# A change to a kernel

A Trainium2 kernel in Tile. Each change is traced through the code before it is run; then its result is given, and at the end why.

## The inputs

From the reference program:

~~~python
D_MODEL = 1024
BATCH = 1
SEQ = 256
DEPTH = 1
ATT_HEADS = 8
ATT_KV_HEADS = 2
ATT_HEAD_DIM = 64
ATT_GROUP = ATT_HEADS // ATT_KV_HEADS
WINDOW = 128
BLOCK = 128
ML_HEADS = 4
ML_HEAD_DIM = 128
ML_CHUNK = 64
CONV_WIDTH = 4
MEM_LEN = 256
X_HEADS = 4
X_HEAD_DIM = 128
N_GROUPS = 4
EXPERTS_PER_GROUP = 8
N_EXPERTS = N_GROUPS * EXPERTS_PER_GROUP
TOP_K = 2
D_EXPERT = 512
MOE_BLOCK = 128
EPS = 1e-6
ATT_Q = ATT_HEADS * ATT_HEAD_DIM
ATT_KV = ATT_KV_HEADS * ATT_HEAD_DIM
ML_W = ML_HEADS * ML_HEAD_DIM
MIX_WIDTH = ATT_Q + ML_W
IN_SPLITS = [ATT_Q, ATT_KV, ATT_KV, 2 * ML_W, ML_W, ML_W, 2 * ML_HEADS]
IN_COLS = sum(IN_SPLITS)
IN_OFFSETS = [int(v) for v in np.cumsum(IN_SPLITS)[:-1]]
DEPTH_2 = 2
N_MIXERS = 4
D_FF = 2816
REL_BUCKETS = 32
REL_MAX_DIST = 2048
REL_HEADS = 8
A_HEADS = 8
A_HEAD_DIM = D_MODEL // A_HEADS
IDX_HEADS = 8
IDX_DIM = 64
TOPK_MAX = 256
Q_BLOCK = 128
A_IN = 3 * D_MODEL + IDX_HEADS * IDX_DIM + IDX_DIM + IDX_HEADS
B_CHUNK = 128
B_GROUPS = 8
def setup_inputs(seed=0):
    out = dict(first_inputs(seed))
    for name, value in second_inputs(seed + 1).items():
        if name != "x":
            out[name + "_2"] = value
    return out
def setup_inputs(seed=0):
    import zlib
    import numpy as np
    out = dict(_drawn_inputs(seed))
    spreads = {}
    factors = {'norm_cross': 8.0,
     'norm_mem': 4.162,
     'b_router_group': 16.131,
     'b_router_expert': 4.452,
     'b_b_in_2': 4.06,
     'b_ln_g_2': 3.416,
     'b_ln_b_2': 8.0,
     'norm_ffn': 3.106,
     'b_b_sp_2': 3.334}
    for name, (base, spread) in spreads.items():
        noise = np.random.default_rng([zlib.crc32(name.encode()), seed]).standard_normal(out[name].shape)
        drawn = base * np.exp(spread * noise) if base else spread * noise
        out[name] = __import__('jax').numpy.asarray(drawn.astype(out[name].dtype))
    for name, factor in factors.items():
        out[name] = (out[name] * factor).astype(out[name].dtype)
    return out
~~~

## The kernel

This version passes the check below. Parts that the changes do not touch are left out, as marked.

~~~python
import math
from contextlib import ExitStack
import numpy as np
import concourse.bass as bass
import concourse.tile as tile
from concourse import mybir
F32 = mybir.dt.float32
F32R = mybir.dt.float32r
I32 = mybir.dt.int32
AF = mybir.ActivationFunctionType
ALU = mybir.AluOpType
AX = mybir.AxisListType
PSUM = bass.MemoryType.PSUM
DRAM = bass.MemoryType.DRAM
P = 128
S = 256
NT = 2
D = 1024
KD = 8
# ... lines 20 to 27 left out
NE = 32
DE = 512
CAP = 42
EPB = 3
NB = (NE + EPB - 1) // EPB
# ... lines 33 to 101 left out
def weight_plan(io, stages):
# ... lines 103 to 106 left out
        for kp in range(2):
# ... lines 108 to 116 left out
    def o(w, K):
        starts.update(range(len(plan), len(plan) + FINE_O))
        for half in range(2):
            for k0 in range(0, K, 4):
                kk = min(4, K - k0)
# ... lines 122 to 127 left out
    for s in stages:
# ... lines 129 to 144 left out
        elif s == "moe":
            first = len(plan)
# ... lines 147 to 178 left out
class Net:
    def __init__(self, ctx, tc, io, plan):
        self.tc, self.nc, self.io = tc, tc.nc, io
# ... lines 182 to 184 left out
        self.nrm, self.nxt, self.after = None, None, None
        plan, self.starts, self.experts = plan
        self.plan, self.at, self.prepared, self.fetched, self.raws, self.done = plan, 0, 0, 0, {}, {}
        self.cp = ctx.enter_context(tc.tile_pool(name="cst", bufs=1))
        self.rawp, self.live = [ctx.enter_context(tc.tile_pool(name="raw", bufs=R_RAW))], [0, 0]
        self.whp = ctx.enter_context(tc.tile_pool(name="wh", bufs=R_W))
        self.wlp = ctx.enter_context(tc.tile_pool(name="wl", bufs=R_W))
        self.xtp = ctx.enter_context(tc.tile_pool(name="xt", bufs=1))
        self.sm = ctx.enter_context(tc.tile_pool(name="sm", bufs=2))
# ... lines 194 to 225 left out
    def ptr(self):
        return self.ps.tile([P, 512], F32, name=self.n("ptr"), tag="tr", bufs=2)
    def pmi(self):
        return self.ps.tile([P, 512], F32, name=self.n("pmi"), tag="mi", bufs=2)
    def t(self, pool, shape, tag, bufs=1, dt=F32):
        return pool.tile(list(shape), dt, name=self.n(tag), tag=tag, bufs=bufs)
    def bcast(self, dst, row):
        self.nc.gpsimd.dma_start(dst, bass.AP(tensor=row.tensor, offset=row.offset,
                                              ap=[[0, P]] + [list(a) for a in row.ap]))
    def fetch(self, i):
        kk, n, parts, _ = self.plan[i]
        q = 0 if self.live[0] < R_RAW else 1
        self.live[q] += 1
        raw = self.rawp[q].tile([P, 2048], F32, name=self.n("raw"), tag="raw")
        r = raw[:, :kk * n].rearrange("p (k n) -> p k n", k=kk)
        for src, off, cols in parts:
            self.nc.sync.dma_start(r[:, :, off:off + cols], src.rearrange("(k p) n -> p k n", p=P))
        self.raws[i] = q, r
    def prepare(self, i):
        kk, n, _, pair = self.plan[i]
        q, raw = self.raws.pop(i)
        self.live[q] -= 1
        hi = self.whp.tile([P, 2048], F32R, name=self.n("wh"), tag="wh")
        lo = self.wlp.tile([P, 2048], F32R, name=self.n("wl"), tag="wl")
# ... lines 250 to 265 left out
    def piece(self, kk, n):
        i = self.at
        self.at += 1
        assert self.plan[i][:2] == (kk, n), (i, self.plan[i][:2], kk, n)
        self.ahead(i)
        return self.done.pop(i)
# ... lines 272 to 283 left out
    def mm3(self, ps, ah, al, bh, bl, start, stop):
        mm = self.nc.tensor.matmul
        mm(ps, ah, bh, start=start, stop=False)
        mm(ps, ah, bl, start=False, stop=False)
        mm(ps, al, bh, start=False, stop=stop)
    def split(self, hi, lo, src):
        self.nc.scalar.copy(hi, src)
        self.nc.vector.tensor_tensor(lo, src, hi.bitcast(F32), ALU.subtract)
    def rsqrt(self, v):
        nc = self.nc
        sh = list(v.shape)
        def tl(tag, dt=F32):
            return self.sm.tile(sh, dt, name=self.n(tag), tag=tag, bufs=2)
# ... lines 297 to 310 left out
        o = self.sm.tile(sh, F32, name=self.n("rs_o"), tag="rs_o", bufs=3)
        nc.vector.scalar_tensor_tensor(o, q, 1.5 * 0.375, y, op0=ALU.add, op1=ALU.mult)
        return o
    def stats(self, x, ss, col, w=512):
        for t in range(NT):
            junk = self.sm.tile([P, 512], F32, name=self.n("junk"), tag="junk", bufs=1)
            self.nc.scalar.activation(junk[:, :w], x[:, t], AF.Square, accum_out=ss[:, t, col:col + 1])
    def rstd(self, ss, n, ncol=2):
        nc = self.nc
        v = self.sm.tile([P, NT], F32, name=self.n("rv"), tag="rv", bufs=2)
        if ncol == 2:
            nc.vector.tensor_tensor(v, ss[:, :, 0], ss[:, :, 1], ALU.add)
            src = v
        else:
            src = ss[:, :, 0]
        nc.vector.tensor_scalar(v, src, 1.0 / n, EPS, op0=ALU.mult, op1=ALU.add)
        return self.rsqrt(v)
    def transp(self, src, k0, hi, lo, d0, nk, g=None):
        nc = self.nc
        for k in range(nk):
            pt = self.ptr()[:, :S]
            for t in range(NT):
                nc.tensor.transpose(pt[:, t * P:(t + 1) * P], src[:, t, (k0 + k) * P:(k0 + k + 1) * P], self.ident)
            if g is None:
                self.split(hi[:, d0 + k], lo[:, d0 + k], pt)
            else:
                gc = self.g(g[0], g[1], k) if isinstance(g, tuple) else g[:, k:k + 1]
                nc.scalar.activation(hi[:, d0 + k], pt, AF.Copy, scale=gc)
                nc.vector.scalar_tensor_tensor(lo[:, d0 + k], pt, gc, hi[:, d0 + k].bitcast(F32),
                                               op0=ALU.mult, op1=ALU.subtract)
    def xt(self, pool=None, bufs=1):
        pool = pool or self.xtp
        return (pool.tile([P, KD, S], F32R, name=self.n("xh"), tag="xh", bufs=bufs),
                pool.tile([P, KD, S], F32R, name=self.n("xl"), tag="xl", bufs=bufs))
    def b8(self, pool):
        return pool.tile([P, 2048], F32, name=self.n("b8"), tag="b8", bufs=4)
    def b4(self, pool, n=1024):
        return pool.tile([P, 1024], F32, name=self.n("b4"), tag="b4", bufs=8)[:, :n]
    def norm_half(self, half):
        name, off = self.nxt
        if half == 0:
            self.nrm = self.xt() + (self.t(self.sm, [P, NT, 2], "ss", 2),)
        hi, lo, ss = self.nrm
        k0 = half * 4
        if name == "norm_ffn":
            xT = hi.bitcast(F32)
            for k in range(k0, k0 + 4):
                pt = self.ptr()[:, :S]
                for t in range(NT):
                    self.nc.tensor.transpose(pt[:, t * P:(t + 1) * P], self.x[:, t, k * P:(k + 1) * P], self.ident)
                if k % 2 == 0:
                    self.nc.scalar.activation(xT[:, k], pt, AF.Copy, scale=self.g(name, 0, k))
# ... lines 363 to 368 left out
        else:
            self.transp(self.x, k0, hi, lo, k0, 4, (name, off + k0))
        self.stats(self.x[:, :, half * 512:half * 512 + 512], ss, half)
        if half == 1:
            self.nrm = (hi, lo, self.rstd(ss, D))
    def norm_T(self, name, off):
        if self.nrm is None:
            self.nxt = (name, off)
            for half in range(2):
                self.norm_half(half)
        assert self.nxt == (name, off)
        out, self.nrm, self.nxt = self.nrm, None, self.after
        return out
    def rows_of(self, pool, rstd):
        nc = self.nc
        dg = self.t(pool, [P, NT, P], "rdg")
        for t in range(NT):
            nc.vector.tensor_scalar(dg[:, t], self.ident, rstd[:, t:t + 1], None, op0=ALU.mult)
        pr = self.pmi()[:, :S]
        nc.tensor.matmul(pr, self.ones, dg.rearrange("p t s -> p (t s)"), start=True, stop=True)
# ... lines 389 to 413 stand in the diff
        nc.vector.tensor_tensor(v, v, r1, ALU.mult)
        nc.vector.tensor_tensor(v, v, r1, ALU.mult)
        nc.vector.tensor_scalar(v, v, 1.0 / D, EPS, op0=ALU.mult, op1=ALU.add)
# ... lines 417 to 426 stand in the diff
        for kp in range(2):
            wh, wl = self.piece(4, n)
            for k in range(4):
                kk = kp * 4 + k
                for t in range(NT):
                    tt = slice(t * P, t * P + P)
                    self.mm3(acc[t][:, :n], xt[0][:, kk, tt], xt[1][:, kk, tt], wh[:, k], wl[:, k],
                             kk == 0, kk == KD - 1)
            if mid and kp == 0:
# ... lines 436 to 438 left out
    def projB(self, xt, evac, n=256):
        wh, wl = self.piece(KD, n)
        for j in range(n // P):
            cs = slice(j * P, j * P + P)
            ps = self.acc()[:, :S]
            for k in range(KD):
                self.mm3(ps, wh[:, k, cs], wl[:, k, cs], xt[0][:, k], xt[1][:, k], k == 0, k == KD - 1)
            evac(j, ps)
    def outproj(self, hi, lo, K, scale, mid=None, end=None):
        nc = self.nc
        for half in range(2):
            cs = slice(half * 512, half * 512 + 512)
            acc = [self.acc() for _ in range(NT)]
            def step(k, t, wh, wl):
                tt = slice(t * P, t * P + P)
                self.mm3(acc[t], hi[:, k, tt], lo[:, k, tt], wh, wl, k == 0, k == K - 1)
            def add(t):
                nc.vector.scalar_tensor_tensor(self.x[:, t, cs], acc[t], scale, self.x[:, t, cs],
                                               op0=ALU.mult, op1=ALU.add)
            stop = K
            if end and half == 1:
                stop = 4 * (-(-K // 4) - R_W)
            for k0 in range(0, stop, 4):
                kk = min(4, K - k0)
                wh, wl = self.piece(kk, 512)
                for k in range(kk):
                    for t in range(NT):
                        step(k0 + k, t, wh[:, k], wl[:, k])
                    if half == 0 and mid and k0 + k == 3:
                        mid()
                    if half == 1 and self.nxt and k0 + k == max(K // 2 - 1, 2):
                        self.norm_half(0)
            if stop < K:
                w = [self.piece(min(4, K - k0), 512) for k0 in range(stop, K, 4)]
                for t in range(NT):
                    for k in range(stop, K):
                        wh, wl = w[(k - stop) // 4]
                        step(k, t, wh[:, k % 4], wl[:, k % 4])
                    add(t)
                    end(half, t)
            else:
                for t in range(NT):
                    add(t)
                    if end:
                        end(half, t)
        if self.nxt:
            self.norm_half(1)
    def final_norm(self, pool, row, out):
        nc = self.nc
        gb = self.t(pool, [P, D], "gb")
        self.bcast(gb, row)
        y = self.t(pool, [P, NT, D], "y")
        ss = self.t(self.sm, [P, NT, 2], "ss", 2)
        def end(half, t):
            cs = slice(half * 512, half * 512 + 512)
            junk = self.sm.tile([P, 512], F32, name=self.n("junk"), tag="junk", bufs=1)
            nc.scalar.activation(junk, self.x[:, t, cs], AF.Square, accum_out=ss[:, t, half:half + 1])
            nc.vector.tensor_tensor(y[:, t, cs], self.x[:, t, cs], gb[:, cs], ALU.mult)
            if half == 0:
                return
            v = self.t(self.sm, [P, 1], "fv", 2)
            nc.vector.tensor_tensor(v, ss[:, t, 0:1], ss[:, t, 1:2], ALU.add)
            nc.vector.tensor_scalar(v, v, 1.0 / D, EPS, op0=ALU.mult, op1=ALU.add)
            r = self.rsqrt(v)
            nc.scalar.activation(y[:, t, 0:512], y[:, t, 0:512], AF.Copy, scale=r)
            nc.vector.tensor_scalar(y[:, t, 512:], y[:, t, 512:], r, None, op0=ALU.mult)
            nc.scalar.dma_start(out[t * P:(t + 1) * P, 0:512], y[:, t, 0:512])
            nc.sync.dma_start(out[t * P:(t + 1) * P, 512:], y[:, t, 512:])
# ... lines 507 to 513 stand in the diff
            hlo = self.t(pool, [P, KF, S], "hlo", 1, F32R)
            rel = self.rel_rows(pool, dp) if dp else None
            turn = None
            for jt in range(DFF // 256):
                if jt == 3 and rel:
                    rel()
                hn = self.t(pool, [P, NT, 256], "hn", 2)
                def evac(t, ps):
                    sg = self.t(pool, [P, 256], "sg", 2)
                    nc.scalar.activation(sg, ps[:, :256], AF.Silu, scale=rstd[:, t:t + 1])
                    nc.vector.scalar_tensor_tensor(hn[:, t], ps[:, 256:], rstd[:, t:t + 1], sg,
                                                   op0=ALU.mult, op1=ALU.mult)
                self.projA((hi, lo), 512, evac, turn)
                def turn(hn=hn, jt=jt):
                    pt = self.ptr()
# ... lines 529 to 534 left out
            self.outproj(hhi, hlo, KF, 0.5, turn, self.final_norm(pool, *last) if last else None)
    def mix(self):
        nc, io = self.nc, self.io
        with self.tc.tile_pool(name="mix", bufs=1) as pool:
            hi, lo, rstd = self.norm_T("norm_mix", 0)
            xt = (hi, lo)
            rB = self.rows_of(pool, rstd)
# ... lines 542 to 545 left out
            nc.vector.tensor_scalar(r8, rstd, 0.125, None, op0=ALU.mult)
# ... lines 547 to 549 left out
            for b in range(2):
                self.projB(xt, lambda j, ps, b=b: nc.scalar.copy(qT[:, 2 * b + j], ps))
# ... lines 552 to 556 left out
            self.projB(xt, evkv)
# ... lines 558 to 560 left out
            pv = self.ptr()
            for t in range(NT):
                nc.tensor.transpose(pv[:, t * P:(t + 1) * P], vT[:, t * P:(t + 1) * P], self.ident)
            for t in range(NT):
                nc.scalar.activation(va[:, t], pv[:, t * P:(t + 1) * P], AF.Copy, scale=rstd[:, t:t + 1])
# ... lines 566 to 568 left out
            ssa = self.t(self.sm, [P, NT, 2], "ss", 2)
            self.stats(att, ssa, 0)
            ra = self.rstd(ssa, 512, 1)
# ... lines 572 to 574 left out
            self.projB(xt, lambda j, ps: nc.scalar.copy(gT, ps), n=P)
            gt = self.t(pool, [P, NT, 8], "gt")
            gp = self.ptr()[:, :S].rearrange("p (t n) -> p t n", t=NT)
            for t in range(NT):
                nc.tensor.transpose(gp[:, t], gT[:, t * P:(t + 1) * P], self.ident)
            for t in range(NT):
                nc.vector.scalar_tensor_tensor(gt[:, t], gp[:, t, P - 8:], rstd[:, t:t + 1], self.bg, op0=ALU.mult,
# ... lines 582 to 584 left out
            for b in range(4):
                self.projB(xt, lambda j, ps, b=b: nc.vector.tensor_tensor(xp[:, 2 * b + j], ps, rB, ALU.mult))
            ssm = self.t(self.sm, [P, NT, 2], "ss", 2)
            for half in range(2):
                self.stats(m[:, :, half * 512:half * 512 + 512], ssm, half)
            rm = self.rstd(ssm, D)
            for t in range(NT):
                nc.vector.tensor_scalar(m[:, t], m[:, t], rm[:, t:t + 1], None, op0=ALU.mult)
            self.memT = self.xt(self.keep)
            self.transp(m, 0, self.memT[0], self.memT[1], 0, KD, ("norm_mem", 0))
            ml = self.mlstm_gates(pool, gt)
            for c in range(8):
                cv = self.t(pool, [P, S], "cv", 2)
                nc.scalar.activation(cv, xp[:, c], AF.Identity, scale=self.g("conv_w", 24, c),
# ... lines 599 to 604 left out
                nc.scalar.activation(th, cv, AF.Tanh, scale=0.5)
# ... lines 606 to 609 left out
            self.projA(xt, 512, lambda t, ps: nc.scalar.activation(vm[:, t], ps, AF.Copy, scale=rstd[:, t:t + 1]))
            hr = self.t(pool, [P, NT], "hr")
            nc.vector.tensor_scalar(hr, rstd, 0.5, None, op0=ALU.mult)
            self.projA(xt, 512, lambda t, ps: nc.scalar.activation(so[:, t], ps, AF.Tanh, scale=hr[:, t:t + 1]))
# ... lines 614 to 670 left out
    def mlstm_gates(self, pool, gt):
# ... lines 672 to 678 left out
        nc.scalar.activation(e, e, AF.Exp, scale=-1.0)
# ... lines 680 to 722 left out
        nc.scalar.activation(em, em, AF.Exp, scale=-1.0)
# ... lines 724 to 742 left out
    def mlstm_out(self, pool, ml, vm, so):
# ... lines 744 to 765 left out
        for b in range(NT):
            sq = self.t(self.sm, [P, 512], "junk", 1)
# ... lines 768 to 776 left out
    def cross(self):
        nc, io = self.nc, self.io
        hi, lo, rstd = self.norm_T("norm_cross", 0)
        with self.tc.tile_pool(name="cross", bufs=1) as pool:
            qT = self.t(pool, [P, 4, S], "xq")
            for b in range(2):
                self.projB((hi, lo), lambda j, ps, b=b: nc.vector.tensor_copy(qT[:, 2 * b + j], ps))
            sc = self.t(pool, [P, NT], "xsc")
            nc.vector.tensor_scalar(sc, rstd, 1.0 / math.sqrt(128.0), None, op0=ALU.mult)
# ... lines 786 to 791 left out
            for t in range(NT):
# ... lines 793 to 795 left out
                for h0 in range(0, 4, 2):
# ... lines 797 to 803 left out
                    for i in range(2):
                        h = h0 + i
                        nc.scalar.activation(p[:, h], pv[:, i], AF.Exp, bias=mx[:, h:h + 1], scale=sc[:, t:t + 1],
# ... lines 807 to 811 left out
                for c in range(2):
                    pt = self.ptr()
                    for h in range(4):
                        nc.tensor.transpose(pt[:, h * P:(h + 1) * P], p[:, h, c * P:(c + 1) * P], self.ident)
                    v = pt.rearrange("p (h s) -> p h s", h=4)
                    (nc.scalar.copy if c == 0 else nc.vector.tensor_copy)(pT[:, c, :, t * P:(t + 1) * P], v)
            self.projA(self.memT, 512, lambda t, ps: nc.scalar.copy(mv[:, t], ps))
            for h in range(4):
                po = self.pmi()[:, :S]
                for c in range(2):
# ... lines 822 to 828 stand in the diff
            mv = self.v
            base, m3, rb = mv["base"], mv["m3"], mv["rb"]
            g4, g32 = mv["g4"], mv["g32"]
            esel = self.t(pool, [P, NB, NE], "esel")
            nc.gpsimd.dma_start(esel, io["c_esel"].rearrange("p (b e) -> p b e", b=NB))
            iota = self.t(pool, [P, S], "iota")
            nc.gpsimd.iota(iota, pattern=[[1, S]], base=0, channel_multiplier=0,
                           allow_small_or_imprecise_dtypes=True)
            xT, _, rstd = self.norm_T("norm_ffn", 0)
# ... lines 838 to 840 left out
            lp = self.ptr()[:, :72].rearrange("p (t n) -> p t n", t=NT)
            for t in range(NT):
                nc.tensor.transpose(lp[:, t], lT[:, t * P:(t + 1) * P], self.ident[:36, :36])
            xsh = self.t(pool, [P, NT, D], "xsh", 1, F32R)
            xsl = self.t(pool, [P, NT, D], "xsl", 1, F32R)
            for t in range(NT):
                xs = self.t(pool, [P, D], "xs", 1)
                nc.scalar.activation(xs, self.x[:, t], AF.Copy, scale=rstd[:, t:t + 1])
                nc.scalar.copy(xsh[:, t], xs)
                nc.gpsimd.tensor_tensor(xsl[:, t], xs, xsh[:, t].bitcast(F32), ALU.subtract)
# ... lines 851 to 855 left out
            for t in range(NT):
                nc.vector.scalar_tensor_tensor(lg[:, t], lp[:, t], rstd[:, t:t + 1], rb, op0=ALU.mult, op1=ALU.add)
            gl, el = lg[:, :, 0:4], lg[:, :, 4:36]
            def first(v, mx, idx, n, tag):
# ... lines 860 to 869 left out
            gi = least(first(gl, [gm[:, t:t + 1] for t in range(NT)], g4, 4, "rg"), "rgi")
            off = rt("roff", 4)
            for t in range(NT):
                nc.vector.tensor_scalar(off[:, t], g4, gi[:, t:t + 1], 1.0, op0=ALU.is_equal, op1=ALU.subtract)
            me = rt("rme", NE)
            nc.vector.scalar_tensor_tensor(me.rearrange("p t (g e) -> p t g e", g=4),
                                           off[:, :, :, None].to_broadcast([P, NT, 4, 8]), -NEG,
# ... lines 877 to 880 left out
            q1 = first(me, [m8[:, t, 0:1] for t in range(NT)], g32, NE, "r1")
            q2 = first(me, [m8[:, t, 1:2] for t in range(NT)], g32, NE, "r2")
# ... lines 883 to 886 left out
            A = self.t(pool, [P, NT, NE], "rA", 1, F32R)
            G, A1, A2 = rt("rG", NE), rt("rA1", NE), rt("rA2", NE)
# ... lines 889 to 895 left out
            rp = self.pmi()[:, :2 * NE].rearrange("p (t n) -> p t n", t=NT)
# ... lines 897 to 900 left out
            ov, rk = rt("rov", NE), rt("rrk", NE)
            nc.vector.tensor_scalar(ov, rp, float(CAP), 2.0 ** 20, op0=ALU.is_ge, op1=ALU.mult)
            nc.vector.tensor_tensor(rk, rp, base[:, None, :].to_broadcast([P, NT, NE]), ALU.add)
            nc.vector.tensor_tensor(rk, rk, ov, ALU.add)
            for t in range(NT):
                for i, a in enumerate((A1, A2)):
                    jk = self.t(pool, [P, NE], "rjk", 4)
                    nc.vector.scalar_tensor_tensor(jk, a[:, t], 1.0, rk[:, t], op0=ALU.mult, op1=ALU.mult,
                                                   accum_out=pos[:, i, t:t + 1])
            Go = self.t(pool, [P, NT, NE], "rGo")
            flag = self.t(pool, [P, 1], "rflag", 1, I32)
            tm = rt("rtm", NE)
            def weights():
                ge = rt("rge", 4)
                nc.vector.tensor_tensor(ge, gl, wide(gm, 4), ALU.subtract)
                nc.scalar.activation(ge, ge, AF.Exp)
                gs, ex, sm, p1, p2 = (rt("r" + q, 1) for q in ("gs", "ex", "sm", "p1", "p2"))
                nc.vector.tensor_reduce(gs, ge, axis=AX.X, op=ALU.add)
                nc.vector.tensor_tensor(ex, m8[:, :, 1], m8[:, :, 0], ALU.subtract)
                nc.scalar.activation(ex, ex, AF.Exp)
                nc.vector.scalar_tensor_tensor(sm, ex, 1.0, gs, op0=ALU.add, op1=ALU.mult)
                nc.vector.reciprocal(p1, sm)
                nc.vector.tensor_tensor(p2, ex, p1, ALU.mult)
                nc.vector.tensor_tensor(G, A1, wide(p1, NE), ALU.mult)
                nc.vector.tensor_tensor(tm, A2, wide(p2, NE), ALU.mult)
                nc.vector.tensor_tensor(G, G, tm, ALU.add)
            def count_over():
                nc.vector.scalar_tensor_tensor(Go, ov, 2.0 ** -20, G, op0=ALU.mult, op1=ALU.mult)
# ... lines 929 to 932 left out
                nc.vector.tensor_copy(flag, fp)
            st = {}
            def prep(grp):
                nblk = min(2, NB - 2 * grp)
                ns = nblk * P
                Sg = self.t(pool, [P, NT, S], "Sg", 2, F32R)
                for t in range(NT):
# ... lines 940 to 943 left out
                    s1 = self.t(pool, [P, S], "s1", 1)
                    nc.vector.tensor_scalar(s1, iota, pp[:, 0:1], None, op0=ALU.is_equal)
                    nc.vector.scalar_tensor_tensor(Sg[:, t], iota, pp[:, 1:2], s1, op0=ALU.is_equal, op1=ALU.add)
                xb = self.xt(pool if grp % 2 else None)
                st[grp] = (Sg, xb)
                for k in range(KD):
                    pt = self.ptr()[:, :ns]
                    i = 0
                    for t in range(NT):
                        for src in (xsh, xsl):
# ... lines 954 to 957 left out
                    nc.scalar.activation(xb[0][:, k, :ns], pt, AF.Copy, scale=gc)
                    nc.vector.scalar_tensor_tensor(xb[1][:, k, :ns], pt, gc, xb[0][:, k, :ns].bitcast(F32),
                                                   op0=ALU.mult, op1=ALU.subtract)
                    yield
                for b in range(grp * 2, grp * 2 + nblk):
                    sl = slice((b % 2) * P, (b % 2) * P + P)
                    pt = self.ptr()
                    for t in range(NT):
                        nc.tensor.transpose(pt[:, t * P:(t + 1) * P], Sg[:, t, sl].bitcast(F32), self.ident)
                    ST = self.t(pool, [P, S], "ST", 4, F32R)
                    nc.scalar.copy(ST, pt[:, :S])
                    pg = self.ptr()[:, :NE]
                    for t in range(NT):
                        nc.tensor.matmul(pg, Sg[:, t, sl].bitcast(F32), G[:, t], start=t == 0, stop=t == 1)
                    gcol = self.t(pool, [P, 1], "gcol", 4)
                    jk2 = self.t(pool, [P, NE], "rjk2", 2)
                    nc.vector.scalar_tensor_tensor(jk2, pg, 1.0, esel[:, b], op0=ALU.mult, op1=ALU.mult,
# ... lines 975 to 1010 stand in the diff
                elif i == KD:
                    count_over()
# ... lines 1013 to 1018 stand in the diff
                    gen = prep(grp + 1)
                sl = slice((b % 2) * P, (b % 2) * P + P)
                xb = st[grp][1]
                h = self.expert_up(pool, e, (xb[0][:, :, sl], xb[1][:, :, sl]), m3[:, e % EPB:e % EPB + 1])
                if pend is not None:
                    down(*pend)
                pend = (e,) + h
                last = e == min(NE, (grp + 1) * 2 * EPB) - 1
# ... lines 1027 to 1034 stand in the diff
        with tc.If(rv > 0):
            xs = self.t(pool, [P, D], "xs", 1)
            xT = pool.tile([P, KD, S], F32R, name=self.n("xh"), tag="xh", bufs=1).bitcast(F32)
            def over_w():
                w = pool.tile([P, KD, S], F32R, name=self.n("xl"), tag="xl", bufs=1).bitcast(F32)
                return w.rearrange("p a b -> p (a b)").rearrange("p (k n) -> p k n", k=4)
            for t in range(NT):
                nc.vector.tensor_tensor(xs, xsh[:, t].bitcast(F32), xsl[:, t].bitcast(F32), ALU.add)
                for k in range(KD):
                    pt = self.ptr()[:, :P]
# ... lines 1045 to 1047 left out
            with tc.For_i(0, NE, 1) as e:
                gc = self.t(pool, [P, NT], "ogc", 1)
                nc.vector.tensor_copy(gc[:, :, None], Go[:, :, bass.ds(e, 1)])
                hs = []
                gu = [[self.acc() for _ in range(NT)] for _ in range(2)]
                for wi, name in enumerate(("w_e_gate", "w_e_up")):
                    for kp in range(2):
                        r = over_w()
                        nc.sync.dma_start(r, io[name][0, bass.ds(e, 1), kp * 512:kp * 512 + 512].rearrange(
                            "o (k p) n -> p (o k) n", p=P))
                        for k in range(4):
                            kk = kp * 4 + k
                            for t in range(NT):
                                nc.tensor.matmul(gu[wi][t], xT[:, kk, t * P:(t + 1) * P], r[:, k], start=kk == 0,
                                                 stop=kk == KD - 1)
                for t in range(NT):
                    sg = self.t(pool, [P, 512], "esg", 2)
                    nc.scalar.activation(sg, gu[0][t], AF.Silu)
                    h = self.t(pool, [P, 512], "eh", 2)
                    nc.vector.tensor_tensor(h, gu[1][t], sg, ALU.mult)
                    pt = self.ptr()
                    for k in range(4):
                        nc.tensor.transpose(pt[:, k * P:(k + 1) * P], h[:, k * P:(k + 1) * P], self.ident)
                    hT = self.t(pool, [P, 4, P], "ehh", 2, F32R).bitcast(F32)
                    nc.vector.tensor_copy(hT, pt.rearrange("p (k s) -> p k s", k=4))
                    hs.append(hT)
                for hf in range(2):
                    cs = slice(hf * 512, hf * 512 + 512)
                    r = over_w()
                    nc.sync.dma_start(r, io["w_e_down"][0, bass.ds(e, 1), :, cs].rearrange(
                        "o (k p) n -> p (o k) n", p=P))
                    for t in range(NT):
                        py = self.pmi()
                        for k in range(4):
                            nc.tensor.matmul(py, hs[t][:, k], r[:, k], start=k == 0, stop=k == 3)
                        nc.vector.scalar_tensor_tensor(self.x[:, t, cs], py, gc[:, t:t + 1], self.x[:, t, cs],
                                                       op0=ALU.mult, op1=ALU.add)
    def expert_up(self, pool, e, xb, mcol):
        nc, io = self.nc, self.io
        gu = []
        for name in ("w_e_gate", "w_e_up"):
            ps = self.acc()
            for kp in range(2):
                wh, wl = self.piece(4, 512)
                for k in range(4):
                    kk = kp * 4 + k
                    self.mm3(ps, xb[0][:, kk], xb[1][:, kk], wh[:, k], wl[:, k], kk == 0, kk == KD - 1)
            gu.append(ps)
        sg = self.t(pool, [P, 512], "esg", 2)
        nc.scalar.activation(sg, gu[0], AF.Silu)
        h = self.t(pool, [P, 512], "eh", 2)
        nc.vector.scalar_tensor_tensor(h, gu[1], mcol, sg, op0=ALU.mult, op1=ALU.mult)
        pt = self.ptr()
        for k in range(4):
            nc.tensor.transpose(pt[:, k * P:(k + 1) * P], h[:, k * P:(k + 1) * P], self.ident)
        hh = self.t(pool, [P, 4, P], "ehh", 2, F32R)
# ... lines 1104 to 1118 stand in the diff
        nc.gpsimd.dma_start(oneh, io["c_rel"])
        tab = self.t(pool, [REL_BUCKETS, 8], "atab")
        nc.gpsimd.dma_start(tab, io["rel_table_2"])
        scr = dp.tile([8, 384], F32, name="ascr")
        self.rel = dp.tile([P, 8 * 384], F32, name="ascr2")
        def run():
            ps = self.pmi()[:8, :384]
            nc.tensor.matmul(ps, tab, oneh, start=True, stop=True)
# ... lines 1127 to 1129 left out
            self.bcast(self.rel, scr.rearrange("h i -> (h i)"))
        return run
    def mixer_a(self):
        nc, io = self.nc, self.io
        with self.tc.tile_pool(name="ma", bufs=1) as pool, self.tc.tile_pool(name="mad", bufs=1, space=DRAM) as dp:
            lgs = [self.t(pool, [P, 8, P], "alg0"), self.t(pool, [P, 8, S], "alg1")]
            if self.rel is None:
                self.rel_rows(pool, dp)()
            a = self.rel[:, :]
            for b, nk in ((0, P), (1, S)):
                off = a.offset + 127 + (S - nk)
                nc.gpsimd.dma_start(lgs[b], bass.AP(tensor=a.tensor, offset=off, ap=[[8 * 384 - 1, P], [384, 8], [1, nk]]))
            hi, lo, rstd = self.norm_T("norm_g_2", 8)
            xt = (hi, lo)
            rB = self.rows_of(pool, rstd)
# ... lines 1145 to 1151 left out
            self.projB(xt, evki, n=P)
            wp = self.ptr()[:, :P].rearrange("p (t n) -> p t n", t=NT)
            for t in range(NT):
                nc.tensor.transpose(wp[:, t], wT[64:P, t * P:(t + 1) * P], self.ident[64:P, 64:P])
            for b in range(2):
                self.projB(xt, lambda j, ps, b=b: nc.vector.tensor_copy(qi[:, 2 * b + j], ps))
            wi = self.t(pool, [P, NT, 8], "awi")
            r2 = self.t(pool, [P, NT], "ar2")
            nc.vector.scalar_tensor_tensor(r2, rstd, 8.0 ** -0.5, rstd, op0=ALU.mult, op1=ALU.mult)
# ... lines 1161 to 1164 left out
            nc.vector.tensor_scalar(rq, rstd, 128.0 ** -0.5, None, op0=ALU.mult)
            order = (0, 2, 4, 6, 1, 3, 5, 7)
            for b in range(NT):
# ... lines 1168 to 1170 left out
                for h0 in range(0, 8, hb):
# ... lines 1172 to 1178 left out
                    nc.scalar.activation(rl, ps, AF.Relu, scale=0.125)
# ... lines 1180 to 1189 left out
                for _ in range(8):
# ... lines 1191 to 1195 left out
            for b in range(4):
                self.projB(xt, lambda j, ps, b=b: nc.scalar.copy(qT[:, 2 * b + j], ps))
            for b in range(4):
                self.projB(xt, lambda j, ps, b=b: nc.vector.tensor_tensor(kT[:, 2 * b + j], ps, rB, ALU.mult))
            v = self.t(pool, [P, NT, D], "av")
# ... lines 1201 to 1239 left out
            for c in range(2):
                self.projA(xt, 512,
                           lambda t, ps, c=c: nc.scalar.activation(v[:, t, c * 512:c * 512 + 512], ps, AF.Copy,
                                                                   scale=rstd[:, t:t + 1]),
# ... lines 1244 to 1246 left out
    def mixer_b(self):
        nc, io = self.nc, self.io
        H = 3072
        with self.tc.tile_pool(name="mb", bufs=1) as pool:
            wsT = self.t(pool, [P, 8, P], "wsT")
            bsT = self.t(pool, [P, 8], "bsT")
            hi, lo, rstd = self.norm_T("norm_g_2", 32)
            xt = (hi, lo)
            vn = self.t(pool, [P, NT, H], "vn")
            st = self.t(pool, [P, NT, 6, 6], "st")
# ... lines 1257 to 1262 left out
            def spatial_weights():
# ... lines 1264 to 1269 left out
                pt = self.ptr()[:, :8]
                nc.tensor.transpose(pt, bs, self.ident[:8, :8])
                nc.scalar.copy(bsT, pt)
            def zact(dst, ps, bb, t):
                z = self.t(pool, [P, 512], "zz", 2)[:, :ps.shape[-1]]
                nc.vector.scalar_tensor_tensor(z, ps, rstd[:, t:t + 1], bb, op0=ALU.mult, op1=ALU.add)
                nc.scalar.activation(dst, z, AF.Gelu_apprx_tanh)
            for c in range(6):
                bb = self.t(pool, [P, 512], "bb", 2)
                self.bcast(bb, io["b_b_in_2"][0, H + c * 512:H + (c + 1) * 512])
                def evv(t, ps, c=c, bb=bb):
                    dst = vn[:, t, c * 512:(c + 1) * 512]
                    zact(dst, ps, bb, t)
                    nc.vector.bn_stats(st[:, t, c], dst)
                self.projA(xt, 512, evv)
# ... lines 1285 to 1287 left out
            for t in range(NT):
                nc.vector.bn_aggr(mv[:, t], st[:, t])
# ... lines 1290 to 1292 left out
            out = [[self.acc() for _ in range(NT)] for _ in range(2)]
            def upper(g):
                cs = slice(g * 384, (g + 1) * 384)
                bb = self.t(pool, [P, 512], "bb", 2)[:, :384]
                self.bcast(bb, io["b_b_in_2"][0, cs])
                ua = [self.pmi()[:, :384] for _ in range(NT)]
                for kp in range(2):
                    wh, wl = self.piece(4, 384)
                    for k in range(4):
                        kk = kp * 4 + k
                        for t in range(NT):
                            tt = slice(t * P, t * P + P)
                            self.mm3(ua[t], hi[:, kk, tt], lo[:, kk, tt], wh[:, k], wl[:, k], kk == 0, kk == KD - 1)
# ... lines 1306 to 1309 left out
            def norm_v(g):
                cs = slice(g * 384, (g + 1) * 384)
                for t in range(NT):
                    nc.vector.tensor_scalar(vn[:, t, cs], vn[:, t, cs], mv[:, t, 0:1], lr[:, t:t + 1],
                                            op0=ALU.subtract, op1=ALU.mult)
                nc.vector.tensor_tensor(vn[:, :, cs], vn[:, :, cs], lng[:, None, cs].to_broadcast([P, NT, 384]), ALU.mult)
                nc.vector.tensor_tensor(vn[:, :, cs], vn[:, :, cs], lnb[:, None, cs].to_broadcast([P, NT, 384]), ALU.add)
            def spatial(g, u):
                cs = slice(g * 384, (g + 1) * 384)
                for t in range(NT):
                    ps = self.ptr()[:, :384]
                    nc.tensor.matmul(ps, wsT[:, g], vn[:, t, cs], start=True, stop=True)
                    nc.vector.scalar_tensor_tensor(u[:, t], ps, bsT[:, g:g + 1], u[:, t], op0=ALU.add, op1=ALU.mult)
            def turned(u):
                yh = self.t(pool, [P, 3, S], "yTh", 2, F32R)
                yl = self.t(pool, [P, 3, S], "yTl", 2, F32R)
                self.transp(u, 0, yh, yl, 0, 3)
                return yh, yl
            def lower(g, y, half):
                wh, wl = self.piece(3, 512)
                for k in range(3):
                    for t in range(NT):
                        tt = slice(t * P, t * P + P)
                        self.mm3(out[half][t], y[0][:, k, tt], y[1][:, k, tt], wh[:, k], wl[:, k],
                                 g == 0 and k == 0, g == 7 and k == 2)
                    if half == 1 and g == 7 and k == 1 and self.nxt:
# ... lines 1336 to 1349 left out
            for half in range(2):
                c2 = slice(half * 512, half * 512 + 512)
                lower(7, y, half)
                for t in range(NT):
                    nc.vector.tensor_tensor(self.x[:, t, c2], out[half][t], self.x[:, t, c2], ALU.add)
            if self.nxt:
                self.norm_half(1)
STAGES = ("mix", "cross", "moe", "fin1", "f00", "ma", "f01", "f10", "mb", "f11", "fin2")
NORMS = {"mix": ("norm_mix", 0), "cross": ("norm_cross", 0), "moe": ("norm_ffn", 0), "ma": ("norm_g_2", 8),
         "f01": ("norm_g_2", 16), "f10": ("norm_g_2", 24), "mb": ("norm_g_2", 32), "f11": ("norm_g_2", 40)}
def body(tc, io, out, stages=STAGES):
    with ExitStack() as ctx:
        net = Net(ctx, tc, io, weight_plan(io, stages))
        with ExitStack() as first:
            for s, following in zip(stages, stages[1:] + (None,)):
                net.after = NORMS.get(following)
                if s == "mix":
                    net.keep = first.enter_context(tc.tile_pool(name="keep", bufs=1))
                    net.mix()
                elif s == "cross":
# ... lines 1370 to 1376 stand in the diff
                elif s == "ma":
                    net.mixer_a()
                elif s == "f01":
                    net.ffn(16, 0, 1)
                elif s == "f10":
                    net.ffn(24, 1, 0)
                elif s == "mb":
                    net.mixer_b()
                elif s == "f11":
                    net.ffn(40, 1, 1, last=(io["final_g_2"], out) if following == "fin2" else None)
        if stages[-1] != "fin2":
            for t in range(NT):
                tc.nc.sync.dma_start(out[t * P:(t + 1) * P], net.x[:, t])
_INS = ["x", "mem", "norm_mix", "w_in", "b_gates", "conv_w", "conv_b", "att_sinks", "norm_att_out", "norm_ml_out",
        "w_out", "norm_cross", "norm_mem", "w_cq", "w_ckv", "w_co", "norm_ffn", "w_router_group", "b_router_group",
        "w_router_expert", "b_router_expert", "w_e_gate", "w_e_up", "w_e_down", "norm_final", "norm_g_2",
        "final_g_2", "ffn_w_in_2", "ffn_w_out_2", "rel_table_2", "a_w_in_2", "a_w_out_2", "b_w_in_2", "b_b_in_2",
        "b_ln_g_2", "b_ln_b_2", "b_w_sp_2", "b_b_sp_2", "b_w_out_2"]
def kernel(**inputs):
# ... lines 1396 to 1399 left out
    given["x"] = given["x"].reshape(S, D)
    given["mem"] = given["mem"].reshape(S, D)
    given = layout(given)
    arrays, io = {}, {}
    for name, a in given.items():
        arrays[f"in_{name}_dram"] = a
        io[name] = nc.dram_tensor(f"in_{name}_dram", a.shape, mybir.dt.from_np(a.dtype), kind="ExternalInput").ap()
    out = nc.dram_tensor("out_0_dram", (S, D), F32, kind="ExternalOutput").ap()
# ... lines 1408 to 1410 left out
    return r.results[0]["out_0_dram"].reshape(1, S, D)
~~~

## The check

Each version is built for the chip and then run in the instruction-level simulator with its race detector on. The run must end, and the outputs must be finite and agree with the reference within bounds. A version can fail by a data race, a semaphore race, a deadlock, NaN or inf, wrong values, a read of memory that it has not written, or a refusal by the build. The simulator fills memory that was never written with NaN and refuses most reads of bytes that still belong to an earlier tile. Tile gives a tile its slot at its first write; tiles of one tag take their slots in the order in which the code first writes them, while other ready work may be reordered; a deadlock over slots is found when the kernel is built.

## Change 1, to the kernel above

~~~diff
--- before.py
+++ after.py
@@ -389,25 +389,28 @@
         rB = self.t(pool, [P, S], "rB")
         nc.scalar.copy(rB, pr)
         return rB
-    def norm2_T(self, off):
+    def norm2_start(self, pool, off):
         nc = self.nc
-        self.nxt = self.after
-        hi, lo = self.xt()
         gg = self.t(self.sm, [P, KD], "gg", 1)
         a, b = VEC["norm_final"], VEC["norm_g_2"] + off
         nc.vector.tensor_tensor(gg, self.vecT[:, a:a + KD], self.vecT[:, b:b + KD], ALU.mult)
-        s1 = self.t(self.sm, [P, NT, 2], "ss", 2)
-        s2 = self.t(self.sm, [P, NT, 2], "ss2", 1)
-        with self.tc.tile_pool(name="fn", bufs=1) as pool:
-            gb = self.t(pool, [P, D], "gb")
-            self.bcast(gb, self.io["norm_final"])
-            for half in range(2):
-                cs = slice(half * 512, half * 512 + 512)
-                self.transp(self.x, half * 4, hi, lo, half * 4, 4, gg[:, half * 4:half * 4 + 4])
-                self.stats(self.x[:, :, cs], s1, half)
-                for t in range(NT):
-                    nc.vector.tensor_tensor(self.x[:, t, cs], self.x[:, t, cs], gb[:, cs], ALU.mult)
-                self.stats(self.x[:, :, cs], s2, half)
+        gb = self.t(pool, [P, D], "gb")
+        self.bcast(gb, self.io["norm_final"])
+        self.n2 = gg, gb, self.t(self.sm, [P, NT, 2], "ss", 2), self.t(self.sm, [P, NT, 2], "ss2", 1)
+    def norm2_half(self, half):
+        nc = self.nc
+        gg, gb, s1, s2 = self.n2
+        if half == 0:
+            self.nrm = self.xt()
+        hi, lo = self.nrm[:2]
+        cs = slice(half * 512, half * 512 + 512)
+        self.transp(self.x, half * 4, hi, lo, half * 4, 4, gg[:, half * 4:half * 4 + 4])
+        self.stats(self.x[:, :, cs], s1, half)
+        for t in range(NT):
+            nc.vector.tensor_tensor(self.x[:, t, cs], self.x[:, t, cs], gb[:, cs], ALU.mult)
+        self.stats(self.x[:, :, cs], s2, half)
+        if half == 0:
+            return
         r1 = self.rstd(s1, D)
         v = self.t(self.sm, [P, NT], "v2", 1)
         nc.vector.tensor_tensor(v, s2[:, :, 0], s2[:, :, 1], ALU.add)
@@ -417,10 +420,15 @@
         r2 = self.rsqrt(v)
         r = self.t(self.sm, [P, NT], "r12", 1)
         nc.vector.tensor_tensor(r, r1, r2, ALU.mult)
+        self.r1 = r1
+        self.nrm = (hi, lo, r)
+    def norm2_T(self):
+        (hi, lo, r), self.nrm, self.nxt = self.nrm, None, self.after
         for t in range(NT):
             for half in range(2):
                 cs = slice(half * 512, half * 512 + 512)
-                nc.vector.tensor_scalar(self.x[:, t, cs], self.x[:, t, cs], r1[:, t:t + 1], None, op0=ALU.mult)
+                self.nc.vector.tensor_scalar(self.x[:, t, cs], self.x[:, t, cs], self.r1[:, t:t + 1], None,
+                                             op0=ALU.mult)
         return hi, lo, r
     def projA(self, xt, n, evac, mid=None):
         acc = [self.acc() for _ in range(NT)]
@@ -507,7 +515,7 @@
         return end
     def ffn(self, off, i, j, first=False, dp=None, last=None):
         nc, io = self.nc, self.io
-        hi, lo, rstd = self.norm2_T(off) if first else self.norm_T("norm_g_2", off)
+        hi, lo, rstd = self.norm2_T() if first else self.norm_T("norm_g_2", off)
         KF = DFF // P
         with self.tc.tile_pool(name=self.n("ffn"), bufs=1) as pool:
             hhi = self.t(pool, [P, KF, S], "hhi", 1, F32R)
@@ -822,7 +830,7 @@
                     nc.tensor.matmul(po, mv[:, c, h * P:(h + 1) * P], pT[:, c, h], start=c == 0, stop=c == 1)
                 self.split(oh[:, h], ol[:, h], po)
             self.outproj(oh, ol, 4, 1.0)
-    def moe(self):
+    def moe(self, norm2=None):
         nc, io = self.nc, self.io
         with self.tc.tile_pool(name="moe", bufs=1) as pool:
             self.fetch_more()
@@ -975,36 +983,55 @@
                                                    accum_out=gcol)
                     st["b", b] = (ST, gcol)
                     yield
+            back = []
+            def gathered(b, hf, yb):
+                yh, yl = back[-1][1:]
+                gcol = st["b", b][1]
+                nc.scalar.activation(yh[:, hf], yb[hf], AF.Copy, scale=gcol)
+                nc.vector.scalar_tensor_tensor(yl[:, hf], yb[hf], gcol, yh[:, hf].bitcast(F32),
+                                               op0=ALU.mult, op1=ALU.subtract)
+            def spread(hf):
+                cs = slice(hf * 512, hf * 512 + 512)
+                for t in range(NT):
+                    pu = self.ptr()
+                    tt = slice(t * P, t * P + P)
+                    for n, (ST, yh, yl) in enumerate(back):
+                        nc.tensor.matmul(pu, ST[:, tt], yh[:, hf], start=n == 0, stop=False)
+                        nc.tensor.matmul(pu, ST[:, tt], yl[:, hf], start=False, stop=n == len(back) - 1)
+                    nc.vector.tensor_tensor(self.x[:, t, cs], pu, self.x[:, t, cs], ALU.add)
             def down(e, hh, hl):
                 b = e // EPB
                 exps = [q for q in range(b * EPB, b * EPB + EPB) if q < NE]
                 if e == exps[0]:
                     st["y"] = [self.pmi() for _ in range(2)]
+                    back.append((st["b", b][0],) + tuple(self.t(pool, [P, 2, 512], q, 2, F32R) for q in ("yh", "yl")))
                 yb = st["y"]
-                self.expert_down(e, hh, hl, yb, e == exps[0], e == exps[-1])
-                if e != exps[-1]:
-                    return
-                ST, gcol = st["b", b]
-                yh = self.t(pool, [P, 2, 512], "yh", 2, F32R)
-                yl = self.t(pool, [P, 2, 512], "yl", 2, F32R)
-                for hf in range(2):
-                    nc.scalar.activation(yh[:, hf], yb[hf], AF.Copy, scale=gcol)
-                    nc.vector.scalar_tensor_tensor(yl[:, hf], yb[hf], gcol, yh[:, hf].bitcast(F32),
-                                                   op0=ALU.mult, op1=ALU.subtract)
-                back = st.setdefault("back", [])
-                back.append((ST, yh, yl))
-                if b % 2 == 0 and b < NB - 1:
+                w = [self.piece(2, 1024) for _ in range(2)] if e == NE - 1 else None
+                def part(kk, hf, wh, wl):
+                    cs = slice(hf * 512, hf * 512 + 512)
+                    self.mm3(yb[hf], hh[:, kk], hl[:, kk], wh[:, kk % 2, cs], wl[:, kk % 2, cs],
+                             e == exps[0] and kk == 0, e == exps[-1] and kk == 3)
+                if e < NE - 1:
+                    for kp in range(2):
+                        wh, wl = self.piece(2, 1024)
+                        for k in range(2):
+                            for hf in range(2):
+                                part(kp * 2 + k, hf, wh, wl)
+                    if e == exps[-1]:
+                        for hf in range(2):
+                            gathered(b, hf, yb)
+                        if b % 2:
+                            for hf in range(2):
+                                spread(hf)
+                            back.clear()
                     return
                 for hf in range(2):
-                    cs = slice(hf * 512, hf * 512 + 512)
-                    for t in range(NT):
-                        pu = self.ptr()
-                        tt = slice(t * P, t * P + P)
-                        for n, (ST, yh, yl) in enumerate(back):
-                            nc.tensor.matmul(pu, ST[:, tt], yh[:, hf], start=n == 0, stop=False)
-                            nc.tensor.matmul(pu, ST[:, tt], yl[:, hf], start=False, stop=n == len(back) - 1)
-                        nc.vector.tensor_tensor(self.x[:, t, cs], pu, self.x[:, t, cs], ALU.add)
-                back.clear()
+                    for kk in range(4):
+                        part(kk, hf, *w[kk // 2])
+                    gathered(b, hf, yb)
+                    spread(hf)
+                    if norm2 is not None:
+                        self.norm2_half(hf)
             for i, _ in enumerate(prep(0)):
                 if i == 0:
                     weights()
@@ -1013,6 +1040,8 @@
             pend = None
             gen = iter(())
             for e in range(NE):
+                if e == 1:
+                    self.overflow(pool, flag, xsh, xsl, Go)
                 b = e // EPB
                 grp = b // 2
                 if e == grp * 2 * EPB + 2 and grp + 1 < (NB + 1) // 2:
@@ -1027,8 +1056,9 @@
                 for i, _ in enumerate(gen):
                     if i >= 2 and not last:
                         break
+            if norm2 is not None:
+                self.norm2_start(pool, norm2)
             down(*pend)
-            self.overflow(pool, flag, xsh, xsl, Go)
     def overflow(self, pool, flag, xsh, xsl, Go):
         nc, io, tc = self.nc, self.io, self.tc
         rv = nc.values_load(flag[0:1, 0:1], min_val=0, max_val=2 * S)
@@ -1104,15 +1134,6 @@
         hl = self.t(pool, [P, 4, P], "ehl", 2, F32R)
         self.split(hh, hl, pt.rearrange("p (k s) -> p k s", k=4))
         return hh, hl
-    def expert_down(self, e, hh, hl, yb, first, last):
-        for kp in range(2):
-            wh, wl = self.piece(2, 1024)
-            for k in range(2):
-                kk = kp * 2 + k
-                for hf in range(2):
-                    cs = slice(hf * 512, hf * 512 + 512)
-                    self.mm3(yb[hf], hh[:, kk], hl[:, kk], wh[:, k, cs], wl[:, k, cs],
-                             first and kk == 0, last and kk == 3)
     def rel_rows(self, pool, dp):
         nc, io = self.nc, self.io
         oneh = self.t(pool, [REL_BUCKETS, 384], "aoneh")
@@ -1370,7 +1391,7 @@
                     net.cross()
                     first.close()
                 elif s == "moe":
-                    net.moe()
+                    net.moe(0 if following == "fin1" else None)
                 elif s == "f00":
                     net.ffn(0, 0, 0, "fin1" in stages,
                             ctx.enter_context(tc.tile_pool(name="rel", bufs=1, space=DRAM)) if following == "ma" else None)
~~~

### Trace

1. Hunks in order.
 - `norm2_T` becomes `norm2_start` (gg, gb, two `ss` tiles), `norm2_half` (transposes, stats, x scaling, `self.nrm`) and a short `norm2_T`. Tags: `gg`, `gb` (now in the moe pool), `ss`, `ss2`, `xh`/`xl` of `xtp`, `tr`.
 - `ffn` calls `norm2_T()` with no offset.
 - `moe` takes `norm2`.
 - `down` is rewritten with `gathered`, `spread`, `part` and a special path for e = 31. Tags `yh`, `yl` (2 buffers), `mi` and `tr` (PSUM), weight pieces.
 - `self.overflow(...)` moves from after the last `down` to the top of trip e == 1.
 - `norm2_start` runs before the last `down(*pend)`.
 - `expert_down` is deleted.
 - `body` passes offset 0 to `moe` when `fin1` follows.

2. The new norm split, names. `self.n2` is set in `norm2_start`, which precedes the last `down(*pend)`, where `norm2_half(hf)` reads it. `norm2_half(0)` sets `self.nrm = self.xt()`, and `norm2_half(1)` reads `self.nrm[:2]` and later stores `(hi, lo, r)`. `self.nrm` was set to None by `norm_T("norm_ffn", 0)` inside `moe`. `norm2_T` unpacks three values, and `self.r1` is stored. After `moe`, `net.after` is `NORMS.get("fin1")`, which is None, so `self.nxt` is None during the expert loop; at f00 `self.after` is the `ma` entry. The names close.

3. The order on x. For hf = 0 the last trip runs `spread(0)`, which adds to `x[:, t, 0:512]`, and then `norm2_half(0)` reads and scales those same columns. `spread(1)` touches columns 512 to 1023 only. Is any x addition later than the norm? Previously overflow came after every spread and before the norm; now it is at e == 1, before the first spread at b = 1. All additions precede the norm.

4. `back` in `down`. At e = 0, b = 0: one entry is appended, with `ST`, `yh`, `yl`. At e = 2, `gathered(0, ...)` fills it; b % 2 is 0, so no spread. At e = 3 a second entry is appended. At e = 5, `gathered(1, ...)` uses `back[-1]`, then both spreads run and the list is cleared. Two live `yh` tiles fit 2 buffers. At b = 9 (e = 27 to 29) the list is cleared again; b = 10 holds experts 30 and 31. At e = 31 one entry exists, `start=n == 0` and `stop=n == len(back) - 1` are right for it, and `e == exps[-1]` holds. The e = 31 path takes both pieces first, and goes through kk 0 to 3 per half with `w[kk // 2]` and `wh[:, kk % 2, cs]`, the same product set as before. Each `yb[hf]` is its own PSUM tile, and its first matmul was at e = 30 with `start`. The arithmetic closes.

5. `xh`/`xl` at the end. The last groups are 4 (`xtp`) and 5 (`pool`), since `self.xt(pool if grp % 2 else None)`. `norm2_half(0)` takes `xtp` slots whose last readers are the expert_up matmuls of group 4, long issued. That closes.

6. The space for `gb`. It adds 4 KiB per partition to the moe pool. The total cannot be formed, because several allocations and R_RAW, R_W are left out.

7. Overflow's inputs at e == 1. `flag` is written by `count_over()` at `elif i == KD` during `prep(0)`, which has been run through before the expert loop; `Go` is written there too. `xsh` and `xsl` are complete. The sources exist.

8. Overflow's pool tags at the new place, one at a time. `xs`: one buffer, its earlier tiles consumed. `pool` `xh`/`xl`: group 1's `self.xt(pool)` first appears in `prep(1)`, which starts at e = 2, after overflow. `esg` and `eh`: the e = 0 tiles had their last readers inside `expert_up(0)`. `ehh`: the e = 0 tile is different, and step 9 follows it.

9. `ehh` by hand. Trip e = 0: `expert_up` ends with `hh = self.t(pool, [P, 4, P], "ehh", 2, F32R)`, written by `split`. `pend` is None, so `down` is not called; `pend = (e,) + h` holds hh(0). Trip e = 1: the first statement is `self.overflow(pool, flag, xsh, xsl, Go)`. Only afterwards come `expert_up(1)` and then `down(*pend)` for expert 0, the sole reader of hh(0) through `part`. So hh(0) holds one of the two `ehh` slots across the whole overflow block.

10. What does overflow need from `ehh`? In its `For_i` body, for t = 0 and t = 1: `hT = self.t(pool, [P, 4, P], "ehh", 2, F32R).bitcast(F32)`, then `hs.append(hT)`. The pool is the same moe pool, the tag the same, the count 2. Both are read later by `nc.tensor.matmul(py, hs[t][:, k], r[:, k], ...)`, for hf = 0 and again for hf = 1. Live tiles at hT(1)'s first write: hh(0), hT(0), hT(1). That is three on two slots.

11. Can hT(0) free its slot before hT(1) is written? The `py` tiles share tag `mi` and are first written in code order: (hf 0, t 0), (hf 0, t 1), (hf 1, t 0). The second one needs hs[1], and the third still reads hs[0]. So hT(0) stays live until after hT(1) has been written and read. No.

12. Can `down(0)` be moved ahead, to free hh(0)? Its first write goes to `st["y"] = [self.pmi() for _ in range(2)]`, tag `mi`. Tiles of one tag get their first writes in code order, and overflow's `py` tiles come earlier in code with tag `mi`. Those writes need hT(1). So hT(1) waits for the release of hh(0), hh(0) waits for `down(0)`, and `down(0)` waits for `py`, which waits for hT(1). Moreover, the block is under `tc.If(rv > 0)`, scheduled as a unit, and its instructions cannot be interleaved with those outside it. The cycle is closed in either view.

13. Does it depend on whether the flag is zero at run time? No. The slots are assigned when the kernel is built, and the `If` body is traced whatever rv turns out to be. The former place, after `down(*pend)` for e = 31, had every `ehh` tile released, so the two hT tiles fitted.

14. The remaining places of the moved block. `mi` has 2 buffers, and at e == 1 no `st["y"]` exists yet, so `py` has free banks. `ehl` of e = 0 stays live, but overflow takes no `ehl`. The four `gu` accumulators come from `acc`, whose count is left out; the e = 0 accumulators have been read by then. Prefetched weight pieces stay in their own pools and are not taken by overflow, which uses pool `xl` for its weights.

15. Weighing. The split norm, the list handling and the reordered x additions close. The one fault is the tag `ehh`: two slots, one pinned by hh(0) across overflow, and two more tiles wanted at once inside it. It is certain on every schedule and is met at build time, before any value is computed. An overrun of space from `gb` is possible but not shown by the printed lines. The forecast is a slot deadlock found at the build.

Verdict before the run: it deadlocks (chance of passing: 4 in 100).

### Result

The version deadlocked.

~~~text
DeadlockException: Deadlock detected!
Tile rpp1105_5467 (needed by I-5468, InstTensorScalarPtr from kernel.py::951) is waiting for a slot of tag 'rpp' of pool 'moe' (bufs=2); all of that tag's slots are held by rpp918_4598, rpp920_4603.
Tile s1921_4605 (needed by I-4606, InstTensorScalarPtr from kernel.py::953) is waiting for a slot of tag 's1' of pool 'moe' (bufs=1); all of that tag's slots are held by s1919_4600.
Tile Sg917_4597 (needed by I-4602, InstTensorScalarPtr from kernel.py::954) is waiting for a slot of tag 'Sg' of pool 'moe' (bufs=2); all of that tag's slots are held by Sg543_2859, Sg730_3728.
Tile wh494_2630 (needed by I-2632, InstTensorCopy from kernel.py::263) is waiting for a slot of tag 'wh' of pool 'wh' (bufs=3); all of that tag's slots are held by wh438_2375, wh441_2399, wh491_2612.
Tile ehh478_2568 (needed by I-2448, BassTileConditionalBlock from kernel.py::1065) is waiting for a slot of tag 'ehh' of pool 'moe' (bufs=2); only 1 of that tag's slots is held (by ehh446_2430), but this control-flow block can't start until as many are free as its body uses.
Tile raw497_2647 (needed by I-2648, InstDMACopy from kernel.py::242) is waiting for a slot of tag 'raw' of pool 'raw' (bufs=4); all of that tag's slots are held by raw437_2373, raw440_2397, raw490_2610, raw493_2628.
If the tiles on a line above must be live at the same time, raise bufs= for their tag or give some of them another tag.
  line 1429, in kernel: with tile.TileContext(nc) as tc:
~~~

## Trying a fix

Steps 9 to 12 found it: ehh446_2430 is hh(0), one of `bufs=2`, and the block needing ehh478_2568 cannot start with one slot free. The rpp, s1, Sg, wh and raw lines wait behind it. Calling overflow before `expert_up(0)` leaves both slots free.

~~~diff
--- before.py
+++ after.py
@@ -1040,7 +1040,6 @@
             pend = None
             gen = iter(())
+            self.overflow(pool, flag, xsh, xsl, Go)
             for e in range(NE):
-                if e == 1:
-                    self.overflow(pool, flag, xsh, xsl, Go)
                 b = e // EPB
                 grp = b // 2
~~~

Before the loop no expert has written `ehh`, `ehl`, `esg` or `eh`, and `prep(0)` has run out, so `flag` and `Go` exist. Both `ehh` slots are free for the block, and every addition to x still precedes the norm. No tile is added. What remains is a fault behind the deadlock: the weight pieces prefetched across the block, whose code is left out. That does not look likely to bite. Chance of passing: 86 in 100.

The patched version passed the check.

The run confirms that with overflow ahead of the loop the build finds an order and the values agree; it was not run on a chip. The patch cures the fault for the check and keeps overflow early. It gives up the one trip's delay: the block now stands before all expert work, so `expert_up(0)` can no longer precede it. That `ehh446_2430` is hh(0), and that five lines wait behind the block, are inferences from the code.

## Why change 1 failed

The rule is in the message: a control-flow block "can't start until as many are free as its body uses". The body keeps two `hT` tiles in `hs`, so it needs both slots of its tag, and any tile of that tag written before the block and read after it closes the cycle if, as step 12 found for `down(0)`, its last reader cannot be moved ahead of the block. Before the change the block stood after the last `down(*pend)`, when no such tile was left.

On a chip. The build stops while the instructions are being ordered, so no program exists and nothing reaches a chip.

The trace in hindsight. The forecast before the run was right. Steps 9 and 10 decided it, and step 12 gave both the `mi` order and the block as a unit; the message states the block's slot rule, and the count of two comes from the code.

False: step 9, "the sole reader of hh(0) through `part`". `split` also reads it, in `nc.vector.tensor_tensor(lo, src, hi.bitcast(F32), ALU.subtract)`; `down(0)` is the last reader, and the finding stands.

Step 6 left space open. The patched version keeps `gb`, so the build has room. Step 14 left the `acc` count open; the patched version passes with overflow before `expert_up(0)`, which does not test that count at e == 1. Step 15 names one fault, and moving the one call is enough to pass.

To carry over. When a control-flow block stands between a tile's write and its last reader, count for each tag the slots still held there plus those that the block's body uses, and compare with `bufs`.
